# Attention part of the layer: step order of transposes and value products, and the contraction rows of some score and value matmuls

A Trainium2 kernel in raw Bass, reviewed for correctness before it was run.

## The reference

~~~python
import math
import jax
import jax.numpy as jnp
from jax import lax
import numpy as np
D_MODEL = 1024
BATCH = 1
SEQ = 256
DEPTH = 2
CHUNK = 64
Q_BLOCK = 128
NORM_EPS = 1e-6
MAX_STREAM_OFFSET = 4096
GDN_HEADS = 8
GDN_DK = 128
GDN_DV = 128
CONV_WIDTH = 4
GDN_QKV = 2 * GDN_HEADS * GDN_DK + GDN_HEADS * GDN_DV
GDN_Z = GDN_HEADS * GDN_DV
MLA_HEADS = 8
MLA_Q_LORA = 384
MLA_KV_LORA = 256
MLA_NOPE = 128
MLA_ROPE = 64
MLA_V = 128
MLA_QK_DIM = MLA_NOPE + MLA_ROPE
ROPE_BASE = 10000.0
D_FF = 4 * D_MODEL
N_BRANCHES = 2
PROJ_SIZES = (GDN_QKV, GDN_Z, GDN_HEADS, GDN_HEADS, MLA_Q_LORA, MLA_KV_LORA, MLA_ROPE, N_BRANCHES * D_MODEL)
PROJ_WIDTH = GDN_QKV + GDN_Z + 2 * GDN_HEADS + MLA_Q_LORA + MLA_KV_LORA + MLA_ROPE + N_BRANCHES * D_MODEL
kernel_name = "hybrid_gdn_mla_sandwich_trunk"
def _rms_norm(x, w):
    xf = x.astype(jnp.float32)
    y = xf * lax.rsqrt(jnp.mean(xf * xf, axis=-1, keepdims=True) + NORM_EPS)
    return (y * w.astype(jnp.float32)).astype(x.dtype)
def _l2_norm(x):
    return x * lax.rsqrt(jnp.sum(x * x, axis=-1, keepdims=True) + NORM_EPS)
def _split_cols(t, sizes):
    outs, start = [], 0
    for s in sizes:
        outs.append(t[..., start:start + s])
        start += s
    return outs
def _causal_conv(x, w):
    s = x.shape[1]
    xp = jnp.pad(x, ((0, 0), (CONV_WIDTH - 1, 0), (0, 0)))
    out = xp[:, 0:s] * w[0]
    for j in range(1, CONV_WIDTH):
        out = out + xp[:, j:j + s] * w[j]
    return out
def _rope(x, cos, sin):
    half = x.shape[-1] // 2
    x1, x2 = x[..., :half], x[..., half:]
    return jnp.concatenate([x1 * cos - x2 * sin, x2 * cos + x1 * sin], axis=-1)
def _gated_delta_rule(q, k, v, g, beta):
    out_dtype = v.dtype
    q, k, v, g, beta = (t.astype(jnp.float32) for t in (q, k, v, g, beta))
    b, s, h, dk = q.shape
    dv = v.shape[-1]
    n = s // CHUNK
    q = q * dk ** -0.5
    to_chunks = lambda t: t.reshape(b, n, CHUNK, h, t.shape[-1]).transpose(0, 3, 1, 2, 4)
    q, k, v = to_chunks(q), to_chunks(k), to_chunks(v)
    g = g.reshape(b, n, CHUNK, h).transpose(0, 3, 1, 2)
    beta = beta.reshape(b, n, CHUNK, h).transpose(0, 3, 1, 2)
    gc = jnp.cumsum(g, axis=-1)
    idx = jnp.arange(CHUNK)
    incl = idx[:, None] >= idx[None, :]
    strict = idx[:, None] > idx[None, :]
    decay = jnp.exp(jnp.where(incl, gc[..., :, None] - gc[..., None, :], -jnp.inf))
    kb = k * beta[..., None]
    vb = v * beta[..., None]
    kk = jnp.einsum('bhncd,bhnmd->bhncm', kb, k) * decay
    lower = jnp.where(strict, kk, 0.0) + jnp.eye(CHUNK, dtype=kk.dtype)
    rhs = jnp.concatenate([vb, kb * jnp.exp(gc)[..., None]], axis=-1)
    sol = lax.linalg.triangular_solve(lower, rhs, left_side=True, lower=True, unit_diagonal=True)
    u, w = sol[..., :dv], sol[..., dv:]
    qk = jnp.einsum('bhncd,bhnmd->bhncm', q, k) * decay
    q_decay = q * jnp.exp(gc)[..., None]
    k_to_end = k * jnp.exp(gc[..., -1:] - gc)[..., None]
    g_end = jnp.exp(gc[..., -1])
    xs = tuple(jnp.moveaxis(t, 2, 0) for t in (qk, q_decay, k_to_end, u, w, g_end))
    def step(state, inp):
        qk_i, qd_i, kend_i, u_i, w_i, gend_i = inp
        v_new = u_i - jnp.einsum('bhck,bhkv->bhcv', w_i, state)
        o = jnp.einsum('bhck,bhkv->bhcv', qd_i, state) + jnp.einsum('bhcm,bhmv->bhcv', qk_i, v_new)
        state = state * gend_i[..., None, None] + jnp.einsum('bhck,bhcv->bhkv', kend_i, v_new)
        return state, o
    state0 = jnp.zeros((b, h, dk, dv), jnp.float32)
    _, o = lax.scan(step, state0, xs)
    o = o.transpose(1, 0, 3, 2, 4).reshape(b, s, h, dv)
    return o.astype(out_dtype)
def _chunk_causal_attention(q, k, v):
    b, s, h, dq = q.shape
    dv = v.shape[-1]
    nb = s // Q_BLOCK
    scale = dq ** -0.5
    k_chunk = jnp.arange(s) // CHUNK
    q_blocks = q.reshape(b, nb, Q_BLOCK, h, dq).transpose(1, 0, 2, 3, 4)
    def attend(args):
        qb, blk = args
        scores = jnp.einsum('bqhd,bkhd->bhqk', qb, k).astype(jnp.float32) * scale
        q_chunk = (blk * Q_BLOCK + jnp.arange(Q_BLOCK)) // CHUNK
        mask = k_chunk[None, :] <= q_chunk[:, None]
        p = jax.nn.softmax(jnp.where(mask, scores, -jnp.inf), axis=-1)
        return jnp.einsum('bhqk,bkhd->bqhd', p.astype(v.dtype), v)
    out = lax.map(attend, (q_blocks, jnp.arange(nb)))
    return out.transpose(1, 0, 2, 3, 4).reshape(b, s, h * dv)
def setup_inputs(seed: int = 0) -> dict:
    key = jax.random.key(seed)
    ks = jax.random.split(key, 20)
    def nrm(k, shape, fan_in):
        return jax.random.normal(k, shape, jnp.float32) * fan_in ** -0.5
    def gain(k, n):
        return 1.0 + 0.02 * jax.random.normal(k, (DEPTH, n), jnp.float32)
    x = jax.random.normal(ks[0], (BATCH, SEQ, D_MODEL), jnp.float32)
    offsets = jax.random.randint(ks[1], (BATCH, 1), 0, MAX_STREAM_OFFSET, dtype=jnp.int32)
    positions = offsets + jnp.arange(SEQ, dtype=jnp.int32)[None, :]
    w_in = nrm(ks[2], (DEPTH, D_MODEL, PROJ_WIDTH), D_MODEL)
    conv_w = nrm(ks[3], (DEPTH, CONV_WIDTH, GDN_QKV), CONV_WIDTH)
    A_log = jnp.log(jax.random.uniform(ks[4], (DEPTH, GDN_HEADS), jnp.float32, 1.0, 16.0))
    dt = jnp.exp(jax.random.uniform(ks[5], (DEPTH, GDN_HEADS), jnp.float32, math.log(1e-3), math.log(1e-1)))
    dt_bias = dt + jnp.log(-jnp.expm1(-dt))
    gdn_norm_w = gain(ks[6], GDN_DV)
    q_a_norm_w = gain(ks[7], MLA_Q_LORA)
    w_uq = nrm(ks[8], (DEPTH, MLA_Q_LORA, MLA_HEADS * MLA_QK_DIM), MLA_Q_LORA)
    kv_a_norm_w = gain(ks[9], MLA_KV_LORA)
    w_ukv = nrm(ks[10], (DEPTH, MLA_KV_LORA, MLA_HEADS * (MLA_NOPE + MLA_V)), MLA_KV_LORA)
    w_branch_a = nrm(ks[11], (DEPTH, GDN_HEADS * GDN_DV, D_MODEL), GDN_HEADS * GDN_DV)
    w_branch_b = nrm(ks[12], (DEPTH, MLA_HEADS * MLA_V, D_MODEL), MLA_HEADS * MLA_V)
    w_out = nrm(ks[13], (DEPTH, D_MODEL, D_MODEL), D_MODEL)
    pre_mix_norm_w = gain(ks[14], D_MODEL)
    post_mix_norm_w = gain(ks[15], D_MODEL)
    pre_ffn_norm_w = gain(ks[16], D_MODEL)
    post_ffn_norm_w = gain(ks[17], D_MODEL)
    w_ff1 = nrm(ks[18], (DEPTH, D_MODEL, D_FF), D_MODEL)
    w_ff2 = nrm(ks[19], (DEPTH, D_FF, D_MODEL), D_FF)
    return {"x": x, "positions": positions, "w_in": w_in, "conv_w": conv_w, "A_log": A_log,
            "dt_bias": dt_bias, "gdn_norm_w": gdn_norm_w, "q_a_norm_w": q_a_norm_w, "w_uq": w_uq,
            "kv_a_norm_w": kv_a_norm_w, "w_ukv": w_ukv, "w_branch_a": w_branch_a, "w_branch_b": w_branch_b,
            "w_out": w_out, "pre_mix_norm_w": pre_mix_norm_w, "post_mix_norm_w": post_mix_norm_w,
            "pre_ffn_norm_w": pre_ffn_norm_w, "post_ffn_norm_w": post_ffn_norm_w, "w_ff1": w_ff1, "w_ff2": w_ff2}
def reference(x, positions, w_in, conv_w, A_log, dt_bias, gdn_norm_w, q_a_norm_w, w_uq, kv_a_norm_w, w_ukv,
              w_branch_a, w_branch_b, w_out, pre_mix_norm_w, post_mix_norm_w, pre_ffn_norm_w, post_ffn_norm_w,
              w_ff1, w_ff2):
    b, s, _ = x.shape
    inv_freq = ROPE_BASE ** (-jnp.arange(0, MLA_ROPE, 2, dtype=jnp.float32) / MLA_ROPE)
    ang = positions.astype(jnp.float32)[..., None] * inv_freq
    cos, sin = jnp.cos(ang).astype(x.dtype), jnp.sin(ang).astype(x.dtype)
    for l in range(DEPTH):
        u = _rms_norm(x, pre_mix_norm_w[l])
        proj = u @ w_in[l]
        qkv_a, z_a, a_a, b_a, cq, ckv, k_rope, gate_logits = _split_cols(proj, PROJ_SIZES)
        qkv_a = jax.nn.silu(_causal_conv(qkv_a, conv_w[l]))
        q_a, k_a, v_a = _split_cols(qkv_a, (GDN_HEADS * GDN_DK, GDN_HEADS * GDN_DK, GDN_HEADS * GDN_DV))
        q_a = _l2_norm(q_a.reshape(b, s, GDN_HEADS, GDN_DK).astype(jnp.float32))
        k_a = _l2_norm(k_a.reshape(b, s, GDN_HEADS, GDN_DK).astype(jnp.float32))
        v_a = v_a.reshape(b, s, GDN_HEADS, GDN_DV)
        g_a = -jnp.exp(A_log[l].astype(jnp.float32)) * jax.nn.softplus(
            a_a.astype(jnp.float32) + dt_bias[l].astype(jnp.float32))
        beta_a = jax.nn.sigmoid(b_a.astype(jnp.float32))
        o_a = _gated_delta_rule(q_a, k_a, v_a, g_a, beta_a)
        o_a = _rms_norm(o_a, gdn_norm_w[l]) * jax.nn.silu(z_a.reshape(b, s, GDN_HEADS, GDN_DV))
        y_a = o_a.reshape(b, s, GDN_HEADS * GDN_DV) @ w_branch_a[l]
        q_b = (_rms_norm(cq, q_a_norm_w[l]) @ w_uq[l]).reshape(b, s, MLA_HEADS, MLA_QK_DIM)
        q_b = jnp.concatenate([q_b[..., :MLA_NOPE], _rope(q_b[..., MLA_NOPE:], cos[:, :, None, :], sin[:, :, None, :])], axis=-1)
        kv_b = (_rms_norm(ckv, kv_a_norm_w[l]) @ w_ukv[l]).reshape(b, s, MLA_HEADS, MLA_NOPE + MLA_V)
        k_nope, v_b = kv_b[..., :MLA_NOPE], kv_b[..., MLA_NOPE:]
        k_pe = jnp.broadcast_to(_rope(k_rope, cos, sin)[:, :, None, :], (b, s, MLA_HEADS, MLA_ROPE))
        k_b = jnp.concatenate([k_nope, k_pe], axis=-1)
        y_b = _chunk_causal_attention(q_b, k_b, v_b) @ w_branch_b[l]
        gates = jax.nn.sigmoid(gate_logits.reshape(b, s, N_BRANCHES, D_MODEL))
        h = gates[:, :, 0] * y_a + gates[:, :, 1] * y_b
        x = x + _rms_norm(h @ w_out[l], post_mix_norm_w[l])
        u = _rms_norm(x, pre_ffn_norm_w[l])
        f = jnp.square(jax.nn.relu(u @ w_ff1[l])) @ w_ff2[l]
        x = x + _rms_norm(f, post_ffn_norm_w[l])
    return x
_drawn_inputs = setup_inputs
def setup_inputs(seed=0):
    import zlib
    import numpy as np
    out = dict(_drawn_inputs(seed))
    spreads = {}
    factors = {'gdn_norm_w': 15.228,
     'q_a_norm_w': 8.0,
     'kv_a_norm_w': 6.715,
     'pre_ffn_norm_w': 2.968,
     'post_ffn_norm_w': 3.231}
    for name, (base, spread) in spreads.items():
        noise = np.random.default_rng([zlib.crc32(name.encode()), seed]).standard_normal(out[name].shape)
        drawn = base * np.exp(spread * noise) if base else spread * noise
        out[name] = jnp.asarray(drawn.astype(out[name].dtype))
    for name, factor in factors.items():
        out[name] = (out[name] * factor).astype(out[name].dtype)
    return out
~~~

## The kernel before

This version passed the check below.

Parts that the change does not touch are left out, as marked.

~~~python
from contextlib import ExitStack
import math
import numpy as np
import concourse.bass as bass
from concourse import mybir
F32 = mybir.dt.float32
F32R = mybir.dt.float32r
I32 = mybir.dt.int32
ALU = mybir.AluOpType
ACT = mybir.ActivationFunctionType
AX = mybir.AxisListType.X
P = 128
DEPTH, D, S = 2, 1024, 256
KD = D // P
NT = S // P
H, DK = 8, 128
ROPE, QL, KVL = 64, 384, 256
KQ, KKV = QL // P, KVL // P
EPS = 1e-6
CHUNK = 64
QKV = 3 * H * DK
FF = 4 * D
KF = FF // P
PIECE = 1024
PI_BELOW = 3.1415925
RING = 4
QUAD = 32
PAIRS = [0, 2, 1, 3]
KK_BANK = [0, 1, 2, 0]
KS_BANK = [4, 3]
QK_BANK = [1, 3, 0, 2]
SIZES = [2, 4, 8, 16]
PRE_MIX, POST_MIX, PRE_FFN, POST_FFN, CONV = 0, KD, 2 * KD, 3 * KD, 4 * KD
QA = CONV + 4 * (QKV // P)
KVA = QA + KQ
GDN = KVA + KKV
ALOG = GDN + 1
DTB = ALOG + H
NPRM = DTB + H
C_ID, C_UT, C_NEG, C_M1, C_IQ, C_LV, C_ONE, C_PERM, C_AM, C_FREQ = 0, 128, 256, 384, 416, 448, 512, 640, 768, 1024
C_SEL = C_FREQ + 4
NCST = C_SEL + 8
def jobs_of_a_layer():
    jobs, n = [], 0
    for kind, numbers, pieces in (("lat", range(3), 2), ("k", range(1), 2), ("z", range(1), 2), ("k", range(1, 4), 2),
                                  ("z", range(1, 4), 2), ("v", range(2), 2), ("gate", range(1), 2), ("v", range(2, 4), 2),
                                  ("q", range(4), 2),
                                  ("kn", range(4), 0.5), ("vt", range(4), 0.5), ("uq", (4, 5, 0, 1, 2, 3), 1),
                                  ("gate", range(1, 8), 2), ("ya", range(4), 2), ("yb", range(4), 2),
                                  ("out", range(4), 2), ("ff1", range(16), 2), ("ff2", range(4), 8)):
# ... lines 51 to 54 left out
JOBS, NPIECE = jobs_of_a_layer()
JOB = {(kind, i): j for j, (kind, i, _) in enumerate(JOBS)}
EVAC_BY_ACT = {"v", "q", "k", "uq", "kn", "vt", "z", "gate"}
NJOB = len(JOBS)
NACT_EVAC = sum(k in EVAC_BY_ACT for k, _, _ in JOBS)
NDVE_EVAC = NJOB - NACT_EVAC
def steps_through(n, job=False):
    if job:
        return sum(len(p) for _, _, p in JOBS[:n + 1])
# ... lines 64 to 66 left out
NSTEP = steps_through(NJOB - 1, job=True)
# ... lines 68 to 70 left out
def schedule():
# ... lines 72 to 119 left out
    for n in range(8):
        behind[2 * n + 2].append(("conv", 4 + n))
        behind[2 * n + 3].append(("silu", 4 + n))
    behind[0] += [("zsilu", i) for i in range(4)]
    for n, at_ in enumerate((7, 9, 10, 13)):
        behind[at_].insert(0, ("vtrans", n))
    for n, at_ in enumerate((1, 3)):
        behind[at_].insert(0, ("ktrans", n))
    steps = [[(step, lv)] for lv in range(len(SIZES)) for step in ("lvP", "lvV")]
    steps += [[(step, 0)] for step in ("pairP", "pairV", "lastP", "lastV")]
    steps += [[(step, 0), (step, 1)] for step in ("t_v0", "t_st", "t_ks", "t_v1")]
    for n, (kind, part, i) in enumerate(between):
        if n == 4:
            half("gate", 0)
        o.extend(steps[n])
        if n == 4:
            job("gate", 0)
        part(kind, i)
        o.extend(behind[n])
    job("kn", 0)
    o += behind[16] + [("q2", 0)]
    job("kn", 1)
    o += [("qk", 0), ("qk", 1), ("qd", 0), ("sign", 0), ("kr", 0)]
    job("kn", 2)
    o += behind[17]
    job("kn", 3)
    o += [("q2", 1), ("q2", 2), ("q2", 3), ("lnexp", 1), ("t_o", 0)]
    job("vt", 0)
    o += [("qk", 2), ("qk", 3), ("qd", 1)]
    job("vt", 1)
    job("vt", 2)
    o.append(("t_o", 1))
    job("vt", 3)
    o.append(("osq", 0))
    for n, i in enumerate((4, 5, 0, 1, 2, 3)):
        job("uq", i)
        if i >= 4:
            late.append(("qrope", i - 4))
        if 1 <= n <= 4:
            o.append(("onrm", n - 1))
        if n < 3:
            o.append(("osq", n + 1))
    o += [("exptanh", 0), ("sc", 0), ("osplit", 0), ("osplit", 1)]
    for n in range(6):
        job("gate", 1 + n)
        if n:
            o.append(("pv", n - 1))
        else:
            o.append(("sc", 1))
        o.append(("tr", n))
        if n + 2 < 6:
            o.append(("sc", n + 2))
        if n < 2:
            o.append(("osplit", 2 + n))
    job("gate", 7)
    o += [("pv", 5), ("lnexp", 2)]
    for i in range(4):
        job("ya", i)
    for i in range(4):
        job("yb", i, "hsplit")
    flush()
    for i in range(4):
        job("out", i)
        if i in (1, 2):
            o.append(("yadd", i - 1))
    o += [("ysum", 0), ("post", 0), ("fsplit_x", 0)]
    for i in range(16):
        o.append(("job", JOB["ff1", i]))
        if i == 0:
            o.append(("squares", 1))
        if i == 1:
            o.append(("norm", 1))
        flush()
        late.append(("fsplit", i))
    flush()
    for i in range(4):
        job("ff2", i)
        if i in (1, 2):
            o.append(("yadd", 1 + i))
    o += [("ysum", 1), ("post", 1)]
    return o
ORDER = schedule()
assert [n for what, n in ORDER if what == "job"] == list(range(NJOB))
def build(nc, x_in, pos_in, w_in, prm_in, cst_in, out):
    with ExitStack() as ctx:
        base = [((nc.sbuf_base + 31) // 32) * 32]
        def at(name, shape, dtype, offset):
            return nc.alloc_sbuf_tensor_at(name, shape, dtype, offset=offset)
        def size(shape):
            return int(np.prod(shape[1:])) * 4
        def keep(name, shape, dtype=F32):
            t = at(name, shape, dtype, base[0])
            base[0] += (size(shape) + 31) // 32 * 32
            return t
        def psum(name):
            return ctx.enter_context(nc.psum_tensor(name, [P, 512], F32))
# ... lines 216 to 234 left out
        KIB = 1024
# ... lines 236 to 247 left out
        DT = ph("DT", [P, 4, 4, P], 76)
        LT = ph("LT", [P, 4, 4, P], 60)
        XT = ph("XT", [P, 4, 4, P], 68)
        AT = DT
# ... lines 252 to 262 left out
        qn = ph("qn", [P, H, S], 99)
        qr = ph("qr", [P, 4, S], 107)
        kn = ph("kn", [P, H, S], 111)
        krz = ph("krz", [P, 2, S], 84)
        gate0 = ph("gate0", [P, 2, S], 86)
        vt = ph("vt", [P, NT, H, DK], 120)
        utmp = ph("utmp", [P, KD, S], 99)
        usq = ph("usq", [P, KD, S], 107)
# ... lines 271 to 284 left out
        E = [ph(f"E{i}", [P, 512], 60 + 2 * i) for i in range(2)]
        PT = [ph(f"PT{i}", [P, 512], 64 + 2 * i) for i in range(2)]
# ... lines 287 to 302 left out
        sides = ctx.enter_context(nc.psum_tensor("sides", [P, 5, 512], F32))
# ... lines 304 to 327 left out
        def S_(name):
            return ctx.enter_context(nc.semaphore(name))
# ... lines 330 to 429 left out
        def _(pe):
# ... lines 431 to 442 left out
            def chunk_products(bank, n, k0, kcount, cols, ahi, alo, first, last, total_k, need=None):
                h_, l_ = whi[n % RING], wlo[n % RING]
                nch = cols // P
                for k in range(kcount):
                    if need is not None:
                        need(k0 + k)
                    for c in range(nch):
                        ws = slice(k * cols + c * P, k * cols + (c + 1) * P)
                        o_ = bank[:, c * S:(c + 1) * S]
                        is_first = first and k == 0 and c == 0
                        is_last = last and k == kcount - 1 and c == nch - 1
                        mm(o_, h_[:, ws], ahi[:, k0 + k, :], start=is_first, stop=False, skip_group_check=True)
                        mm(o_, h_[:, ws], alo[:, k0 + k, :], start=False, stop=False, skip_group_check=True)
                        x_ = mm(o_, l_[:, ws], ahi[:, k0 + k, :], start=False, stop=is_last, skip_group_check=True)
                return x_
            def half(l, j):
                def need(k):
                    if j == JOB["k", 0] and k % 2 == 0:
                        pe.wait_ge(u_lo, due(l, u_lo, k // 2 + 1))
                banks_free(l, j)
                n = JOBS[j][2][0]
                piece(l, n)
                chunk_products(dense[j % 3], n, 0, 4, 256, uh, ul, True, False, KD, need).then_inc(steps_done, 1)
            def job(l, j):
                kind, i, pieces = JOBS[j]
# ... lines 468 to 471 left out
                if kind in ("v", "q", "k", "z", "gate", "lat"):
                    a_, b_ = (xh, xl) if kind == "lat" else (uh, ul)
                    def need(k):
                        if kind == "lat" and i == 0:
                            pe.wait_ge(x_lo, due(l, x_lo, k + 1))
                        if kind == "k" and i == 0 and k % 2 == 0:
                            pe.wait_ge(u_lo, due(l, u_lo, k // 2 + 1))
                    for h_, n in enumerate(pieces):
                        if begun and h_ == 0:
                            continue
                        piece(l, n)
                        r = chunk_products(bank, n, 4 * h_, 4, 256, a_, b_, h_ == 0, h_ == 1, KD, need)
                        r.then_inc(steps_done, 1)
                elif kind in ("ya", "yb", "out"):
                    a_, b_ = {"ya": (oh, ol), "yb": (ah, al), "out": (hh, hl)}[kind]
                    if kind == "yb" and i == 0:
                        pe.wait_ge(pv_lo, due(l, pv_lo, 6))
                    def need(k):
                        if kind == "ya" and i == 0:
                            pe.wait_ge(on_lo, due(l, on_lo, k // 2 + 1))
                        if kind == "out" and i == 0:
                            pe.wait_ge(h_lo, due(l, h_lo, k // 2 + 1))
                    for h_, n in enumerate(pieces):
                        piece(l, n)
                        r = chunk_products(bank, n, 4 * h_, 4, 256, a_, b_, h_ == 0, h_ == 1, KD, need)
                        r.then_inc(steps_done, 1)
                elif kind == "uq":
                    n = pieces[0]
                    piece(l, n)
# ... lines 501 to 503 left out
                    r.then_inc(steps_done, 1)
                elif kind == "kn":
                    n = pieces[0]
                    piece(l, n)
                    if i == 0:
                        pe.wait_ge(lat_lo, due(l, lat_lo, 1))
                    for c in range(2):
                        for k in range(KKV):
                            ws = slice(k * 512 + ((i % 2) * 2 + c) * P, k * 512 + ((i % 2) * 2 + c + 1) * P)
                            o_ = bank[:, c * S:(c + 1) * S]
                            mm(o_, whi[n % RING][:, ws], lath[:, k, :], start=(k == 0), stop=False)
                            mm(o_, whi[n % RING][:, ws], latl[:, k, :], start=False, stop=False)
                            r = mm(o_, wlo[n % RING][:, ws], lath[:, k, :], start=False, stop=(k == KKV - 1))
                    r.then_inc(steps_done, 1)
                elif kind == "vt":
                    n = pieces[0]
                    piece(l, n)
                    t = i % 2
                    for k in range(KKV):
                        a_, b_ = lath[:, k, t * P:(t + 1) * P], latl[:, k, t * P:(t + 1) * P]
                        ws = slice(k * 512, (k + 1) * 512)
                        mm(bank[:], a_, whi[n % RING][:, ws], start=(k == 0), stop=False)
                        mm(bank[:], a_, wlo[n % RING][:, ws], start=False, stop=False)
                        r = mm(bank[:], b_, whi[n % RING][:, ws], start=False, stop=(k == KKV - 1))
                    r.then_inc(steps_done, 1)
                elif kind == "ff1":
                    def need1(k):
                        if i == 0:
                            pe.wait_ge(fu_lo, due(l, fu_lo, k + 1))
                    for h_, n in enumerate(pieces):
                        piece(l, n)
                        r = chunk_products(bank, n, 4 * h_, 4, 256, fuh, ful, h_ == 0, h_ == 1, KD, need1)
                        r.then_inc(steps_done, 1)
                elif kind == "ff2":
                    for h_, n in enumerate(pieces):
                        piece(l, n)
# ... lines 540 to 543 left out
            def norm(l, w):
                q_ = fusq if w else usq
                pe.wait_ge(s_in, 16)
                for c in (0, 1, 4, 5) if w else (0, 1):
                    if w and c % 4 == 0:
                        pe.wait_ge(sq_sum_pool, due(l, sq_sum_pool, c // 4 + 1))
                    if not w and c == 0:
                        pe.wait_ge(sq_sum_dve, due(l, sq_sum_dve, 3))
                    r = mm(side[0][:, 0:S], ones, q_[:, c, :], start=(c == 0), stop=(c == (5 if w else 1)))
# ... lines 553 to 651 left out
            def lvP(l, lv):
# ... lines 653 to 656 left out
                else:
                    pe.wait_ge(lv_xt, due(l, lv_xt, lv))
                for b, g, e, rows in quads():
                    r = mm(side[e][rows, 16 * g:16 * (g + 1)], LT[rows, g, e, rows], evens(Xq[rows, e, g, :], SIZES[lv]),
                           start=True, stop=True)
                r.then_inc(lv_p, 1)
            def lvV(l, lv):
                pe.wait_ge(s_in, 16)
                pe.wait_ge(lv_p_out, due(l, lv_p_out, lv + 1))
                for b, g, e, rows in quads():
                    r = mm(side[e][rows, 16 * g:16 * (g + 1)], XTq[rows, e, g, :], PBq[rows, e, g, 0:16], start=True, stop=True)
                r.then_inc(lv_v, 1)
            def pairP(l, _):
# ... lines 670 to 727 left out
            def t_v1(l, half):
                pe.wait_ge(t_kso, due(l, t_kso, half + 1))
                for e in range(4):
                    h = 4 * half + e
                    r = mm(side[2 + half][:, e * P:(e + 1) * P], XT[:, 2 + half, e, :], rr[:, h, :], start=True, stop=True)
                r.then_inc(t_v1m, 1)
            def t_o(l, half):
                pe.wait_ge(qk_out, due(l, qk_out, 2 + 2 * half))
                pe.wait_ge(qd_out, due(l, qd_out, half + 1))
                for e in range(4):
                    h = 4 * half + e
                    cols = slice(e * P, (e + 1) * P)
                    mm(side[1 - half][:, cols], vn0[:, h, :], AT[:, half, e, :], start=True, stop=True)
                    mm(side[3 - half][:, cols], st[:, h, :], qd[:, h, :], start=True, stop=False)
                    r = mm(side[3 - half][:, cols], vn1[:, h, :], AT[:, 2 + half, e, :], start=False, stop=True)
                r.then_inc(t_om, 1)
            def onrm(l, i):
                pe.wait_ge(on_sq, due(l, on_sq, i + 1))
                if i < 2:
                    pe.wait_ge(t_oo, due(l, t_oo, 2))
                else:
                    pe.wait_ge(on_r, due(l, on_r, 2 * (i - 2) + 1))
                mm(side[2 + i % 2][:], ones, sq[i % 2][:], start=True, stop=True).then_inc(on_mm, 1)
            def qrope(l, i):
                if i == 0:
                    pe.wait_ge(kr_out, due(l, kr_out, 2))
                else:
                    pe.wait_ge(qr_b, due(l, qr_b, 2 * i - 1))
                pe.wait_ge(act_evac, l * NACT_EVAC + evacs_through(JOB["uq", 4 + i])[1])
                mm(side[4][:], perm, qr[:, 2 * i:2 * i + 2, :], start=True, stop=True).then_inc(qr_mm, 1)
            def sc(l, n):
                qt, hs = unit(n)
                w = P * (qt + 1)
                if n == 0:
                    pe.wait_ge(t_oo, due(l, t_oo, 2))
                    pe.wait_ge(kr_out, due(l, kr_out, 2))
                    pe.wait_ge(qr_out, due(l, qr_out, 2))
                    pe.wait_ge(act_evac, l * NACT_EVAC + evacs_through(JOB["uq", 1])[1])
                elif n == 1:
                    pe.wait_ge(act_evac, l * NACT_EVAC + evacs_through(JOB["uq", 3])[1])
                else:
                    pe.wait_ge(sm_mask, due(l, sm_mask, n - 1))
                for e, h in enumerate(hs):
                    o_ = side[n % 2][:, e * w:(e + 1) * w]
                    mm(o_, qn[:, h, qt * P:(qt + 1) * P], kn[:, h, 0:w], start=True, stop=False)
                    r = mm(o_, qr[:, h // 2, qt * P:(qt + 1) * P], krz[:, h % 2, 0:w],
                           start=False, stop=True)
                r.then_inc(sc_mm, 1)
            def tr(l, n):
                pe.wait_ge(sm_out, due(l, sm_out, n + 1))
                if n == 0:
                    pe.wait_ge(on_r, due(l, on_r, 5))
                else:
                    pe.wait_ge(tr_out, due(l, tr_out, n))
                for e in range(4):
                    r = nc.tensor.transpose(side[2][:, e * P:(e + 1) * P], E[n % 2][:, e * P:(e + 1) * P], ident)
                r.then_inc(tr_mm, 1)
            def pv(l, n):
                qt, hs = unit(n)
                pe.wait_ge(tr_out, due(l, tr_out, n + 1))
                if n >= 2:
                    pe.wait_ge(pv_lo, due(l, pv_lo, n - 1))
                else:
                    pe.wait_ge(on_r, due(l, on_r, 8))
                for e, h in enumerate(hs):
                    o_ = side[3 + n % 2][:, e * P:(e + 1) * P]
                    for kt in range(qt + 1):
                        p_ = PT[n % 2][:, (e * (qt + 1) + kt) * P:(e * (qt + 1) + kt + 1) * P]
                        r = mm(o_, vt[:, kt, h, :], p_, start=(kt == 0), stop=(kt == qt))
                r.then_inc(pv_mm, 1)
            def ysum(l, w):
                pe.wait_ge(y_add, due(l, y_add, 2 * w + 2))
                for n in range(2):
                    if n:
                        pe.wait_ge(y_sq, due(l, y_sq, 4 * w + 4))
                    for e in range(2):
                        r = mm(side[1][:, 0:S], ones, sq[n][:, e * S:(e + 1) * S], start=(n == 0 and e == 0),
                               stop=(n == 1 and e == 1))
                r.then_inc(y_mm, 1)
            do = dict(norm=norm, logits=logits, dt=dt, job=job, gc=gc, vtrans=vtrans, ksum=ksum, latn=latn, kr=kr_, ktrans=ktrans, kk=kk, qk=qk,
                      lvP=lvP, lvV=lvV, pairP=pairP, pairV=pairV, lastP=lastP, lastV=lastV, half=half, t_v0=t_v0, t_st=t_st, t_ks=t_ks, t_v1=t_v1, t_o=t_o, onrm=onrm,
                      sc=sc, tr=tr, pv=pv, ysum=ysum, qrope=qrope)
            for l in range(DEPTH):
                for what, n in ORDER:
                    if what in do:
                        do[what](l, n)
        @block.scalar
        def _(act):
            A = nc.scalar.activation
            def copy(o_, i_):
                return A(o_, i_, ACT.Copy)
            def split_hi(n):
                s = n % RING
                w = piece_width(n % NPIECE)
                act.wait_ge(loaded[s], (n // RING + 1) * 16)
                act.wait_ge(steps_done, n // NPIECE * NSTEP + steps_through(n % NPIECE - RING) + RING)
                copy(whi[s][:, 0:w], raw[s][:, 0:w]).then_inc(hi_ready, 1)
            def rsqrt(l, rises, n, out_, in_, scale, bias_exp, bias_ln=eps_col):
                A(out_, in_, ACT.Ln, scale=scale, bias=bias_ln).then_inc(rises, 1)
                act.wait_ge(rises, due(l, rises, 2 * n + 1))
                A(out_, out_, ACT.Exp, scale=-0.5, bias=bias_exp).then_inc(rises, 1)
            def x_there(l, w, c):
                if l == 0 and w == 0:
                    act.wait_ge(s_x[c], 16)
                else:
                    x_pair = x_by_pool if c % 2 else x_by_dve
                    act.wait_ge(x_pair, due(l, x_pair, 1 + 2 * w + c // 2))
            def xsplit(l, part):
                for e in (range(2), range(2, KD))[part]:
                    if e % 2 == 0:
                        x_there(l, 0, e // 2)
                    if l == 0 and e == 0:
                        act.wait_ge(s_prm, 16)
                    A(xh[:, e, :], xT[:, e, :], ACT.Identity,
# ... lines 842 to 871 left out
            def logits(l, part):
                if part == 0:
# ... lines 874 to 876 left out
                    A(sm[:, 2, :], sm[:, 1, :], ACT.Exp, scale=-1.0).then_inc(ab_ex, 1)
                elif part == 1:
                    act.wait_ge(ab_w, due(l, ab_w, 1))
                    A(sm[:, 4, :], sm[:, 3, :], ACT.Ln).then_inc(ab_ln, 1)
# ... lines 881 to 884 left out
            def job(l, j):
                kind, i, _ = JOBS[j]
                bank = dense[j % 3]
                if kind not in EVAC_BY_ACT and kind not in ("lat", "out", "ff2"):
                    return
                act.wait_ge(steps_done, products_done(l, j))
                pair = slice(2 * i, 2 * i + 2)
                if kind in ("v", "q", "k"):
# ... lines 893 to 900 left out
                    copy(cb[n % 2][:], bank[:]).then_inc(act_evac, 1)
                elif kind == "lat":
                    if i < 2:
                        A(sq_kv[:] if i == 0 else sq_q[:, 0:512], bank[:], ACT.Square).then_inc(lat_sq, 1)
                    else:
                        A(sq_q[:, 512:768], bank[:, 0:S], ACT.Square).then_inc(lat_sq, 1)
                elif kind == "uq":
                    dst = qn[:, pair, :] if i < 4 else qr[:, 2 * (i - 4):2 * (i - 4) + 2, :]
                    copy(dst, bank[:]).then_inc(act_evac, 1)
                elif kind == "kn":
                    copy(kn[:, pair, :], bank[:]).then_inc(act_evac, 1)
                elif kind == "gate":
                    c = slice(2 * (i % 4), 2 * (i % 4) + 2)
                    A(gates[:, i // 4, c, :] if i else gate0[:], bank[:], ACT.Tanh, scale=0.5).then_inc(act_evac, 1)
                elif kind == "vt":
                    h0 = 4 * (i // 2)
                    if i == 0:
                        act.wait_ge(kr_out, due(l, kr_out, 2))
                    copy(vt[:, i % 2, h0:h0 + 4, :], bank[:]).then_inc(act_evac, 1)
                elif kind == "z":
                    copy(zs[:, pair, :], bank[:]).then_inc(act_evac, 1)
                elif kind in ("out", "ff2"):
                    w = kind == "ff2"
                    if i >= 2:
# ... lines 925 to 983 left out
            def x1(l, _):
                act.wait_ge(kk_out, due(l, kk_out, 4))
                for b in range(4):
                    rows = slice(QUAD * b, QUAD * (b + 1))
                    copy(XTq[rows], by_e(LT[rows, :, :, rows])).then_inc(x1_copied, 1)
            def side_quads(rows, c0):
                return sides[rows, 0:4, c0:c0 + 4 * QUAD].rearrange("p e (g c) -> p e g c", c=QUAD)
            def pairP(l, _):
                act.wait_ge(pair_p, due(l, pair_p, 1))
# ... lines 993 to 996 left out
                for b in range(2):
                    rows = slice(QUAD * b, QUAD * (b + 1))
                    copy(by_e(W64[rows, :, :, rows]), Xq[rows]).then_inc(w_diag, 1)
            def pairV(l, _):
                act.wait_ge(pair_v, due(l, pair_v, 1))
# ... lines 1002 to 1005 left out
                for b in range(4):
                    rows = slice(QUAD * b, QUAD * (b + 1))
                    copy(by_e(XT[rows, :, :, rows]), XTq[rows]).then_inc(xt_diag, 1)
            def lastP(l, _):
                for t in range(2):
# ... lines 1011 to 1020 left out
            def t_o(l, half):
                hs = slice(4 * half, 4 * half + 4)
                act.wait_ge(t_om, due(l, t_om, half + 1))
                copy(oT[:, hs, 0:P], side[1 - half][:])
                copy(oT[:, hs, P:2 * P], side[3 - half][:]).then_inc(t_oo, 1)
            def onrm(l, i):
                act.wait_ge(on_mm, due(l, on_mm, i + 1))
# ... lines 1028 to 1030 left out
            def osplit(l, i):
                act.wait_ge(on_z, due(l, on_z, i + 1))
                copy(oh[:, 2 * i:2 * i + 2, :], oT[:, 2 * i:2 * i + 2, :]).then_inc(on_hi, 1)
            def sc(l, n):
                act.wait_ge(sm_sub, due(l, sm_sub, n + 1))
                A(E[n % 2][:], E[n % 2][:], ACT.Exp, scale=float((DK + ROPE) ** -0.5)).then_inc(sm_exp, 1)
            def tr(l, n):
# ... lines 1038 to 1040 left out
                copy(PT[n % 2][:], side[2][:]).then_inc(tr_out, 1)
            def pv(l, n):
                qt, hs = unit(n)
                nh = len(hs)
                act.wait_ge(pv_mm, due(l, pv_mm, n + 1))
                copy(ah[:, hs[0]:hs[0] + nh, qt * P:(qt + 1) * P], side[3 + n % 2][:, 0:nh * P]).then_inc(pv_hi, 1)
            def exptanh(l, _):
                nc.scalar.preload_act_table_set("exp_and_others")
# ... lines 1049 to 1057 left out
            do = dict(xsplit=xsplit, trig=trig, sq=sq_, squares=squares, norm=norm, fsplit_x=fsplit_x, logits=logits, job=job, silu=silu, ksq=ksq, ksr=ksr, q2=q2_, osq=osq, lnexp=lnexp, latn=latn, latm=lat_scale,
                      dexp=dexp, eg=eg, zsilu=zsilu, x1=x1, pairP=pairP, pairV=pairV, lastP=lastP, lastV=lastV, t_st=t_st, t_o=t_o, onrm=onrm, osplit=osplit, sc=sc, tr=tr, pv=pv, exptanh=exptanh,
                      hsplit=hsplit, post=post, fsplit=fsplit)
            nc.scalar.preload_act_table_set("natural_log_exp_and_others")
# ... lines 1062 to 1069 left out
            for l in range(DEPTH):
                for (what, n), pieces in steps_with_splits(l):
                    for p_ in pieces:
                        split_hi(p_)
                    if what in do:
                        do[what](l, n)
        @block.vector
        def _(dve):
            V = nc.vector
            TT, TS, STT = V.tensor_tensor, V.tensor_scalar, V.scalar_tensor_tensor
# ... lines 1080 to 1119 left out
            def logits(l, part):
                by_t = lambda n: sm[:, n, :].rearrange("p (t n) -> p t n", t=NT)
                over_t = lambda ap: ap.rearrange("p (a n) -> p a n", a=1).broadcast_to([P, NT, H])
                if part == 0:
# ... lines 1124 to 1126 left out
                    TS(by_t(0)[:, :, 8:16], raw_[:, :, 8:16], -1.0, None, ALU.mult).then_inc(ab_z, 1)
                elif part == 1:
                    dve.wait_ge(ab_ex, due(l, ab_ex, 1))
                    TS(sm[:, 3, :], sm[:, 2, :], 1.0, None, ALU.add).then_inc(ab_w, 1)
# ... lines 1131 to 1202 left out
            def kr_(l, _):
# ... lines 1204 to 1208 left out
                TT(kra[0:64, :], krx[0:64, :], cosT[0:64, :], ALU.mult).then_inc(kr_b, 1)
                V.memset(krz[64:128, 0, :], 0.0)
                V.memset(krz[0:64, 1, :], 0.0)
                dve.wait_ge(kr_b, due(l, kr_b, 2))
                for e in range(2):
                    TT(krz[64 * e:64 * (e + 1), e, :], krb[:], kra[0:64, :], ALU.add).then_inc(kr_out, 1)
            def qrope(l, i):
                q_ = qr[:, 2 * i:2 * i + 2, :]
                tmp = E[i][:].rearrange("p (c s) -> p c s", c=2)
                dve.wait_ge(qr_mm, due(l, qr_mm, i + 1))
# ... lines 1219 to 1275 left out
            def t_ks(l, half):
                hs = slice(4 * half, 4 * half + 4)
                dve.wait_ge(t_ksm, due(l, t_ksm, half + 1))
                TT(rr[:, hs, :], heads4(side[half][:]), along(small(11, 1, 4 * half), P), ALU.mult).then_inc(t_kst, 1)
                dve.wait_ge(t_kst, due(l, t_kst, half + 1))
                TT(rr[:, hs, :], vtok[:, 1, hs, :], rr[:, hs, :], ALU.subtract).then_inc(t_kso, 1)
            def onrm(l, i):
                o_ = oT[:, 2 * i:2 * i + 2, :].rearrange("p c s -> p (c s)")
                dve.wait_ge(on_r, due(l, on_r, 2 * i + 2))
                STT(o_, o_, col(l, GDN), rn[i % 2][:], ALU.mult, ALU.mult).then_inc(on_o, 1)
            def osplit(l, i):
                p_ = slice(2 * i, 2 * i + 2)
                dve.wait_ge(on_hi, due(l, on_hi, i + 1))
                TT(ol[:, p_, :], oT[:, p_, :], f32(oh[:, p_, :]), ALU.subtract).then_inc(on_lo, 1)
            def sc(l, n):
                qt, hs = unit(n)
                nh, w = len(hs), P * (qt + 1)
                e_ = E[n % 2][:].rearrange("p (e c) -> p e c", e=nh)
                mask = amask[:, P * (1 - qt):2 * P]
                dve.wait_ge(sc_mm, due(l, sc_mm, n + 1))
                if n >= 2:
# ... lines 1297 to 1307 left out
                TT(e_, e_, along(rs[:, 0:nh], w), ALU.mult).then_inc(sm_out, 1)
            def pv(l, n):
                qt, hs = unit(n)
                nh = len(hs)
                dve.wait_ge(pv_hi, due(l, pv_hi, n + 1))
                where = (slice(None), slice(hs[0], hs[0] + nh), slice(qt * P, (qt + 1) * P))
                TT(al[where], side[3 + n % 2][:, 0:nh * P].rearrange("p (e c) -> p e c", e=nh), f32(ah[where]),
                   ALU.subtract).then_inc(pv_lo, 1)
            def job(l, j):
# ... lines 1317 to 1323 left out
                if kind == "ya":
                    dve.wait_ge(act_evac, l * NACT_EVAC + evacs_through(JOB["gate", i])[1])
                    STT(hA[:, pair, :], gates[:, 0, pair, :] if i else gate0[:], 1.0, b2, ALU.add, ALU.mult).then_inc(dve_evac, 1)
                elif kind == "lat":
                    dve.wait_ge(lat_sq, due(l, lat_sq, i + 1))
                    for c in range(2 if i < 2 else 1):
# ... lines 1330 to 1334 left out
                    x_.then_inc(dve_evac, 1)
                elif kind in ("out", "ff2"):
                    w = kind == "ff2"
                    dve.wait_ge(y_sq, due(l, y_sq, 4 * w + i + 1))
# ... lines 1339 to 1341 left out
                    x_.then_inc(dve_evac, 1)
                elif kind == "yb":
                    dve.wait_ge(act_evac, l * NACT_EVAC + evacs_through(JOB["gate", 4 + i])[1])
                    STT(hB[i % 2][:].rearrange("p (c s) -> p c s", c=2), gates[:, 1, pair, :], 1.0, b2, ALU.add,
                        ALU.mult).then_inc(dve_evac, 1)
                    dve.wait_ge(dve_evac, l * NDVE_EVAC + evacs_through(j)[1])
                    TT(hA[:, pair, :], hA[:, pair, :], hB[i % 2][:].rearrange("p (c s) -> p c s", c=2),
                       ALU.add).then_inc(h_sum, 1)
                elif kind == "ff1":
                    if i == 0:
                        dve.wait_ge(rnorm, due(l, rnorm, 4))
                    STT(fr[i % 4][:].rearrange("p (c s) -> p c s", c=2), b2, 0.0, over_heads(rn[1][:, 0:S], 2), ALU.max,
                        ALU.mult).then_inc(dve_evac, 1)
            def hsplit(l, i):
                p_ = slice(2 * i, 2 * i + 2)
                dve.wait_ge(h_hi, due(l, h_hi, i + 1))
                STT(hl[:, p_, :], hA[:, p_, :], 0.5, f32(hh[:, p_, :]), ALU.mult, ALU.subtract).then_inc(h_lo, 1)
            def post(l, w):
                dve.wait_ge(y_r, due(l, y_r, 2 * w + 2))
# ... lines 1361 to 1368 left out
                def low(c):
                    if w == 0:
                        x_pair = x_by_pool if c % 2 else x_by_dve
                        dve.wait_ge(x_pair, due(l, x_pair, 3 + c // 2))
                        for e in (2 * c, 2 * c + 1):
                            dve.wait_ge(fu_hi, due(l, fu_hi, e + 1))
                            STT(ful[:, e, :], xT[:, e, :], col(l, PRE_FFN + e), f32(fuh[:, e, :]), ALU.mult,
                                ALU.subtract).then_inc(fu_lo, 1)
                    elif l + 1 < DEPTH:
                        for e in (2 * c, 2 * c + 1):
                            x_low(l + 1, e)
# ... lines 1380 to 1393 left out
            do = dict(xsplit=xsplit, sqsum=sqsum, norm=norm, logits=logits, gc=gc, dt=dt, ksc=ksc, vtrans=vtrans, conv=conv, latn=latn, latm=lat_scale, latl=lat_low, kr=kr_, qrope=qrope, ktrans=ktrans,
                      kk=kk, qk=qk, x1=x1, lvP=lvP, lvV=lvV, t_v0=t_v0, t_v1=t_v1, t_ks=t_ks, onrm=onrm, osplit=osplit, sc=sc, pv=pv, job=job,
                      hsplit=hsplit, post=post, fsplit=fsplit)
            V.memset(f32(gcT[:]), 0.0).then_inc(s_sel, 1)
# ... lines 1398 to 1401 left out
            for l in range(DEPTH):
                for (what, n), pieces in steps_with_splits(l):
                    for p_ in pieces:
                        split_lo(p_)
                    if what in do:
                        do[what](l, n)
        @block.gpsimd
        def _(pool):
            G = nc.gpsimd.tensor_tensor
            def qd_(l, half):
                hs = slice(4 * half, 4 * half + 4)
                pool.wait_ge(dec_eg, due(l, dec_eg, half + 1))
                pool.wait_ge(silu_done, due(l, silu_done, 10 + 2 * half))
                G(qd[:, hs, :], qT[:, hs, P:2 * P], qd[:, hs, :], ALU.mult).then_inc(qd_out, 1)
            def sign(l, _):
                if l == 0:
# ... lines 1418 to 1445 left out
            def osplit(l, i):
                o_ = oT[:, 2 * i:2 * i + 2, :].rearrange("p c s -> p (c s)")
                pool.wait_ge(on_o, due(l, on_o, i + 1))
                pool.wait_ge(z_silu, due(l, z_silu, 4))
                G(o_, o_, zs[:, 2 * i:2 * i + 2, :].rearrange("p c s -> p (c s)"), ALU.mult).then_inc(on_z, 1)
            def fsplit(l, i):
                pool.wait_ge(dve_evac, l * NDVE_EVAC + evacs_through(JOB["ff1", i])[1])
# ... lines 1453 to 1459 left out
            GS = nc.gpsimd.tensor_scalar
# ... lines 1461 to 1470 left out
            A_ = lambda i: ang[:, i, :]
# ... lines 1472 to 1517 left out
def lay_out_weights(w_in, w_uq, w_ukv, w_a, w_b, w_out, w_ff1, w_ff2):
# ... lines 1519 to 1526 left out
    for lyr in range(DEPTH):
# ... lines 1528 to 1533 left out
        for kind, i, _ in JOBS:
            if kind == "lat":
                if i < 2:
                    wide(w_in[lyr], (ckv0, cq0)[i] + r(256))
                else:
                    wide(last, r(256))
            elif kind in ("k", "v", "q", "z", "gate"):
                wide(w_in[lyr], {"k": k0, "v": v0, "q": q0, "z": z0, "gate": g0}[kind] + 256 * i + r(256))
            elif kind in ("kn", "vt"):
                if i % 2 == 0:
                    cols = np.concatenate([(4 * (i // 2) + e) * 2 * DK + (kind == "vt") * DK + r(DK) for e in range(4)])
# ... lines 1545 to 1566 left out
def kernel(**inputs):
# ... lines 1568 to 1579 left out
    aps = [nc.dram_tensor(n, v.shape, mybir.dt.from_np(v.dtype), kind="ExternalInput").ap() for n, v in arrays.items()]
    out = nc.dram_tensor("out_t", (P, KD, S), F32, kind="ExternalOutput").ap()
# ... lines 1582 to 1586 left out
~~~

## The change

The change reorders the tail of the attention loop, so that for units 4 and 5 the transpose of the probabilities is issued before the previous unit's value product. In the score step, the rope product of each unit's last head contracts only over partitions 64 to 127, where `krz` holds data for odd heads, and leaves out the zero half. In the value step, units 3 to 5 do the last head's last key block as two half-height products that accumulate into the same output. Each attention group placed directly before a dense job then ends with a matmul on half of the array rows, and the results should not change.

~~~diff
--- before.py
+++ after.py
@@ -161,13 +161,15 @@
             o.append(("osq", n + 1))
     o += [("exptanh", 0), ("sc", 0), ("osplit", 0), ("osplit", 1)]
     for n in range(6):
         job("gate", 1 + n)
-        if n:
+        if n == 0:
+            o.append(("sc", 1))
+        elif n < 4:
             o.append(("pv", n - 1))
-        else:
-            o.append(("sc", 1))
         o.append(("tr", n))
+        if n >= 4:
+            o.append(("pv", n - 1))
         if n + 2 < 6:
             o.append(("sc", n + 2))
         if n < 2:
             o.append(("osplit", 2 + n))
@@ -769,9 +771,10 @@
                     pe.wait_ge(sm_mask, due(l, sm_mask, n - 1))
                 for e, h in enumerate(hs):
                     o_ = side[n % 2][:, e * w:(e + 1) * w]
                     mm(o_, qn[:, h, qt * P:(qt + 1) * P], kn[:, h, 0:w], start=True, stop=False)
-                    r = mm(o_, qr[:, h // 2, qt * P:(qt + 1) * P], krz[:, h % 2, 0:w],
+                    rows = slice(64, 128) if h == hs[-1] else slice(0, P)
+                    r = mm(o_, qr[rows, h // 2, qt * P:(qt + 1) * P], krz[rows, h % 2, 0:w],
                            start=False, stop=True)
                 r.then_inc(sc_mm, 1)
             def tr(l, n):
                 pe.wait_ge(sm_out, due(l, sm_out, n + 1))
@@ -792,9 +795,13 @@
                 for e, h in enumerate(hs):
                     o_ = side[3 + n % 2][:, e * P:(e + 1) * P]
                     for kt in range(qt + 1):
                         p_ = PT[n % 2][:, (e * (qt + 1) + kt) * P:(e * (qt + 1) + kt + 1) * P]
-                        r = mm(o_, vt[:, kt, h, :], p_, start=(kt == 0), stop=(kt == qt))
+                        if n >= 3 and h == hs[-1] and kt == qt:
+                            mm(o_, vt[0:64, kt, h, :], p_[0:64, :], start=False, stop=False)
+                            r = mm(o_, vt[64:128, kt, h, :], p_[64:128, :], start=False, stop=True)
+                        else:
+                            r = mm(o_, vt[:, kt, h, :], p_, start=(kt == 0), stop=(kt == qt))
                 r.then_inc(pv_mm, 1)
             def ysum(l, w):
                 pe.wait_ge(y_add, due(l, y_add, 2 * w + 2))
                 for n in range(2):
~~~

## The check

The check is the build for the chip, then a run in the instruction-level simulator with its race detector on. The run must end, and the outputs must be finite and agree with the reference within bounds. The ways it can end:

A. it passes
B. a data race: two accesses to the same memory (SBUF, PSUM or DRAM) that nothing orders, a PSUM bank conflict among them
C. a semaphore race: a wait that different increments can meet, or an increment or clear that is not ordered with a wait and can change what the wait sees
D. deadlock or hang: instructions wait on each other for ever, whether the build finds the cycle, the simulator stops, or the run times out
E. NaN or inf turns up in an output or on the way
F. wrong values: finite, but they differ from the reference by more than the check allows
G. a read of memory that was never written or still holds another tile's data, or an access out of bounds
H. the build refuses the kernel: no space, an operand or instruction that the hardware rules do not allow, or a check of the builder such as low-precision accumulation
I. the chip stops the program with an error

## The review, before the run

**Step order.** The new sequence on PE is sc1 tr0 sc2 | pv0 tr1 sc3 | pv1 tr2 sc4 | pv2 tr3 sc5 | tr4 pv3 | tr5 pv4 | gate 7, pv5. Each step still occurs once, so no semaphore total changes.
- `tr(4)` waits for `sm_out` 5 and `tr_out` 4. The first comes from DVE `sc(4)` and the second from ACT `tr(3)`, both placed earlier in every queue.
- `pv(3)` waits for `tr_out` 4 and `pv_lo` 2. `pv(4)` waits for 5 and 3, and `pv(5)` for 6 and 4. All of these are produced earlier.
- ACT now runs tr4 before pv3, which matches PE, so no cycle forms. DVE has no `tr` step, so its order is unchanged.

**PT buffers.** ACT `tr(4)` overwrites `PT[0]`, last read by `pv(2)`. ACT `tr(5)` overwrites `PT[1]`, last read by `pv(3)`. Both reads still precede the matching transpose on PE, so `tr_mm` covers them. `pv(3)` reads `PT[1]` while tr4 fills `PT[0]`, so they are disjoint.

**Banks between engines.** Transposes use `side[2]` and are guarded by `tr_out`. Value products use `side[3 + n % 2]` and are guarded by `pv_lo`. ACT reading `side[2]` while PE writes `side[4]` touches different banks.

**Score rows.** The waits and slices imply units 0 and 1 with four heads at qt=0, then four units with two heads at qt=1. `hs[-1]` is then 3, 7, 1, 3, 5, 7, always odd. `krz[0:64, 1, :]` is zeroed and the data sits in rows 64 to 127, so dropping rows 0 to 63 removes only zeros. Both operands start at partition 64, a legal row position. The preceding `qn` matmul covers all 128 rows and shares row groups with this one, so the two should not run side by side.

**Value rows, arithmetic.** For n >= 3, qt is 1, so the split happens at kt=1 after kt=0 issued `start=True`. Both halves use `start=False`, the written-bits are set, and 64 + 64 rows give the full sum. No uninitialised bytes are read. Only the second half increments `pv_mm`, so the count stays one per unit.

**Value rows, concurrency.** This is the place of least trust. These lines are issued back to back:

`mm(o_, vt[0:64, kt, h, :], p_[0:64, :], start=False, stop=False)`
`r = mm(o_, vt[64:128, kt, h, :], p_[64:128, :], start=False, stop=True)`

The first occupies array rows 0 to 63 and the second rows 64 to 127. They are disjoint row tiles of one tiling mode, and matmuls on disjoint row groups overlap in the array. Both accumulate into the same 128 columns of `side[3 + n % 2]`, in all four partition quadrants.

The Trainium skill, "PSUM — Partial Sum Buffer", says that different row tiles cannot access one PSUM bank at the same time, that software must order them, and that such a pair in one bank and quadrant raises the collision error at four or more columns. Here there are 128 columns and no wait between the two. In-order issue does not separate them.

The visible quadrant products in `lvP` avoid this, because each row tile writes its own output partitions (`side[e][rows, ...]`). The old single 128-row matmul had no such pair. The pattern occurs in units 3, 4 and 5 of both layers.

**Build.** Half-height operands at partitions 0 and 64 are legal, and 32-row tiles are already used. A group check that objects to mixed heights within one accumulation group is possible but unlikely.

The remaining doubt is whether the race detector models row-tile overlap on PE or treats PE writes as serial. In the latter case the values are right and the run passes.

Chances: A 42%, B 48%, C 1%, D 2%, E 0.5%, F 2%, G 0.5%, H 3%, I 1%.

Forecast: B

## The result

The version failed with a data race.

~~~text
PsumBankConflict: PSUM bank conflict (core 0): PE WRITE(sides) and the earlier PE WRITE(sides) both use PSUM bank 7, partitions 0-31, and nothing orders them: the earlier instruction is PE instruction #2228 and engine PE is only synchronized with PE instructions through #2168. PSUM collision: two Tensor Engine matmuls from different row tiles (stationary operands at SBUF partitions 0 and 64, tiling mode 64x128) write the same PSUM bank quadrant (partitions 0-127 and 0-127) without ordering. The PE array runs different row tiles of one tiling mode concurrently; on trn2 this is NRT error 1004 (PSUM_COLLISION) at 4 or more fp32 columns per matmul and silently wrong sums at 1-2 columns. Order the two with a semaphore wait, or put them on different banks. (neuron-cc's scheduler fences such pairs, in a pass concourse does not run; Tile serializes the accesses to each PSUM bank.)
Prior Instruction I-3244 :  PE Matmult out=[dt.float32@sides_set+2176:[[2560, 128], [1, 128]]] in=[dt.float32@PT1_127_set+384:[[512, 64], [1, 128]], dt.float32@vt_107_set+1408:[[2048, 64], [1, 128]]] start_tensor_calc=False stop_tensor_calc=False tile_size=(64, 128) tile_position=(0, 0) 
Current Instruction I-3245 :  PE Matmult out=[dt.float32@sides_set+2176:[[2560, 128], [1, 128]]] in=[dt.float32@PT1_127_set+33152:[[512, 64], [1, 128]], dt.float32@vt_107_set+132480:[[2048, 64], [1, 128]]] start_tensor_calc=False stop_tensor_calc=True tile_size=(64, 128) tile_position=(64, 0)  update:S[pv_mm]++1
~~~

## The repair

A later version passed the same check. Against the failing version:

~~~diff
--- before.py
+++ after.py
@@ -791,20 +791,20 @@
                 if n >= 2:
                     pe.wait_ge(pv_lo, due(l, pv_lo, n - 1))
                 else:
                     pe.wait_ge(on_r, due(l, on_r, 8))
                 for e, h in enumerate(hs):
                     o_ = side[3 + n % 2][:, e * P:(e + 1) * P]
                     for kt in range(qt + 1):
                         p_ = PT[n % 2][:, (e * (qt + 1) + kt) * P:(e * (qt + 1) + kt + 1) * P]
                         if n >= 3 and h == hs[-1] and kt == qt:
-                            mm(o_, vt[0:64, kt, h, :], p_[0:64, :], start=False, stop=False)
-                            r = mm(o_, vt[64:128, kt, h, :], p_[64:128, :], start=False, stop=True)
+                            for d in (slice(0, 64), slice(64, 128)):
+                                r = mm(o_[d], vt[:, kt, h, d], p_, start=False, stop=True)
                         else:
                             r = mm(o_, vt[:, kt, h, :], p_, start=(kt == 0), stop=(kt == qt))
                 r.then_inc(pv_mm, 1)
             def ysum(l, w):
                 pe.wait_ge(y_add, due(l, y_add, 2 * w + 2))
                 for n in range(2):
                     if n:
                         pe.wait_ge(y_sq, due(l, y_sq, 4 * w + 4))
                     for e in range(2):
~~~

## Why

The fault is the pair of half-height products in `pv`:

`mm(o_, vt[0:64, kt, h, :], p_[0:64, :], start=False, stop=False)`
`r = mm(o_, vt[64:128, kt, h, :], p_[64:128, :], start=False, stop=True)`

The stationary operands start at SBUF partitions 0 and 64, so the two matmuls are two row tiles of the 64x128 tiling mode. The message gives `tile_position=(0, 0)` and `tile_position=(64, 0)`. Both write the same `o_`, which is all 128 partitions and the same 128 columns. The PE array can run such tiles at the same time, so both could write the same bank quadrants at once.

The printed operands identify the place.
- Output offset 2176 is 4*512 + 128, which is bank index 4 of `sides` at `e` = 1. The tool calls it PSUM bank 7.
- Index 4 is `3 + n % 2` for odd `n`, and the probabilities come from `PT1`, which agrees.
- The `vt` offset 1408 is 1*1024 + 3*128, so `kt` = 1 and `h` = 3.
- The second operands lie 64 rows further on: 132480 = 64*2048 + 1408 in `vt`, and 33152 = 64*512 + 384 in `PT1`.

The two instructions are I-3244 and I-3245, so nothing stands between them. The waits of `pv` on `tr_out` and on `pv_lo` (or `on_r`) come before the head loop and cannot cover the first half. The tool says that PE is synchronized with its own instructions only through #2168, while the first half is #2228. Issue in program order is not counted as ordering between row tiles.

The product for `kt` = 0 also writes `o_`, but it contracts over all 128 rows. It is not a second row tile of the 64-row mode, and the tool does not name it.

The repair replaces the split of the contraction by a split of the output:

`for d in (slice(0, 64), slice(64, 128)):`
`r = mm(o_[d], vt[:, kt, h, d], p_, start=False, stop=True)`

Each matmul now contracts over all 128 partitions and takes 64 stationary columns. The pair therefore differs in column tile and not in row tile. The outputs are partitions 0 to 63 and 64 to 127, so no quadrant is shared. The Trainium skill, "PSUM — Partial Sum Buffer", permits different column tiles to use one bank on disjoint partitions.

This cures the fault and does not merely silence the check, because the concurrent accumulation into shared quadrants is gone. The product is the same: each output row gets its full 128-term sum on top of the `kt` = 0 result. The single increment stays on the later matmul, so `pv_mm` still rises once per unit. Setting `stop=True` on both marks each half as the last product into its own partitions, and is not what orders anything.

The reordering of `tr` and `pv`, and the 64-row rope product in `sc`, are unchanged in the repair, which passes. Neither caused this failure. In `sc` only one row tile of the 64-row mode writes each score bank per unit, and the products around it are of full height.

The run stopped at this conflict, so it does not show what values the failing version would have produced. No run isolates the other two edits, and none shows whether the half-array products reach their purpose.

## On a chip

Yes, by the Trainium skill's page "PSUM — Partial Sum Buffer" and by the tool's message: two matmuls from different row tiles of one tiling mode that write one bank and quadrant with nothing ordering them raise PSUM_COLLISION, error 1004, at four or more fp32 columns, and here there are 128. This kernel was not run on a chip.

## The review in hindsight

The forecast was right, in both letter and place. The deciding step was to read the two half-height lines as "disjoint row tiles of one tiling mode" that both accumulate into "the same 128 columns" in every quadrant, and then to see that there is "no wait between the two". The comparison with `lvP`, where each row tile writes its own partitions through `side[e][rows, ...]`, showed why those older small-tile matmuls did not conflict.

The doubt left open was whether the race detector models overlap on PE, and it held A at 42%. The run settles that it does. Clearing the rope product in `sc`, because the full-height matmul before it shares its row groups, is consistent with the repair, which keeps that line and passes.

## What to carry to other kernels

When one matmul is split along its contraction rows, check whether both parts write the same PSUM bank and quadrant: different row tiles of one tiling mode may run together, and program order on PE does not keep their writes apart. A semaphore count that comes out right at the end says nothing about the two parts against each other. If half-array matmuls are wanted, splitting the columns of the stationary operand on a quadrant boundary sends the parts to different quadrants and keeps the full contraction; otherwise check that a wait that covers the first part, or an explicit drain, stands between the two, or that they go to different banks and their sums are added afterwards.
